# A change to a kernel

A Trainium2 kernel in raw Bass. Each change is traced through the code before it is run; then its result is given, and at the end why.

## The inputs

From the reference program:

~~~python
D_MODEL = 1024
BATCH = 1
SEQ = 512
DEPTH = 1
CHUNK = 64
Q_BLOCK = 128
HEAD_DIM = 64
H_FOX = 8
H_CHK = 8
W_FOX = H_FOX * HEAD_DIM
W_CHK = H_CHK * HEAD_DIM
LEFT_CHUNKS = 8
MAX_REL = 128
N_REL = 2 * MAX_REL + 1
N_BRANCH = 2
D_FF = 4 * D_MODEL
EPS = 1e-6
NEG = -1e30
N_IN = 3 * W_FOX + H_FOX + 3 * W_CHK + N_BRANCH * D_MODEL
SPLITS = tuple(np.cumsum([W_FOX, W_FOX, W_FOX, H_FOX, W_CHK, W_CHK, W_CHK]).tolist())
DEPTH_2 = 2
N_EVEN = (DEPTH_2 + 1) // 2
N_ODD = DEPTH_2 // 2
DN_ALPHA = (2.0 * DEPTH_2) ** 0.25
DN_BETA = (8.0 * DEPTH_2) ** -0.25
LN_EPS = 1e-5
RMS_EPS = 1e-6
GLA_HEADS = 4
GLA_DK = 64
GLA_DV = 128
GLA_GATE_RANK = 16
GLA_TAU = 16.0
GLA_QK = GLA_HEADS * GLA_DK
GLA_V = GLA_HEADS * GLA_DV
GLA_SPLITS = (GLA_QK, GLA_QK, GLA_V, GLA_V, GLA_GATE_RANK)
GLA_IN = sum(GLA_SPLITS)
GLA_OFFSETS = tuple(int(o) for o in np.cumsum(GLA_SPLITS)[:-1])
RW_HEADS = 8
RW_N = 64
RW_W = RW_HEADS * RW_N
RW_DECAY_RANK = 64
RW_A_RANK = 64
RW_GATE_RANK = 160
def setup_inputs(seed=0):
    out = dict(first_inputs(seed))
    for name, value in second_inputs(seed + 1).items():
        if name != "x":
            out[name + "_2"] = value
    return out
def setup_inputs(seed=0):
    import zlib
    import numpy as np
    out = dict(_drawn_inputs(seed))
    spreads = {}
    factors = {'norm1': 7.732,
     'norm2': 3.188,
     'gla_gate_b_2': 7.721,
     'gla_norm_g_2': 8.0,
     'rwkv_w2_2': 2.979,
     'rwkv_a0_2': 8.0,
     'rwkv_k_k_2': 8.0,
     'rwkv_k_a_2': 8.0,
     'rwkv_r_k_2': 3.261,
     'rwkv_ln_g_2': 8.0,
     'rwkv_ln_b_2': 8.0,
     'mla_q_norm_g_2': 8.0,
     'mla_w_q_b_2': 3.131,
     'mla_kv_norm_g_2': 8.0}
    for name, (base, spread) in spreads.items():
        noise = np.random.default_rng([zlib.crc32(name.encode()), seed]).standard_normal(out[name].shape)
        drawn = base * np.exp(spread * noise) if base else spread * noise
        out[name] = __import__('jax').numpy.asarray(drawn.astype(out[name].dtype))
    for name, factor in factors.items():
        out[name] = (out[name] * factor).astype(out[name].dtype)
    return out
~~~

## The kernel

This version passes the check below. Parts that the changes do not touch are left out, as marked.

~~~python
import math
from contextlib import ExitStack
import numpy as np
import concourse.bass as bass
from concourse import mybir
F32 = mybir.dt.float32
F32R = mybir.dt.float32r
BF16 = mybir.dt.bfloat16
I32 = mybir.dt.int32
ACT = mybir.ActivationFunctionType
ALU = mybir.AluOpType
AX = mybir.AxisListType
P = 128
T = 512
D = 1024
KD = D // P
NT = T // P
HD = 64
# ... lines 19 to 28 left out
    def __init__(self, sem):
        self.sem, self.base = sem, 0
    def at(self, n):
        return self.sem, n + self.base
class Chain:
    def __init__(self, eng, signal, before=0):
        self.eng, self.counter, self.before, self.n = eng, signal, before, 0
# ... lines 36 to 40 left out
    def __init__(self, nc, ctx):
        self.nc, self.ctx, self.counters, self.stage_no = nc, ctx, {}, 0
    def sb(self, ctx, name, shape, dtype=F32, side="left"):
        return ctx.enter_context(self.nc.sbuf_tensor(f"{name}_{self.stage_no}", shape, dtype, side=side))
    def alias(self, name, shape, dtype, at):
        return self.nc.alloc_sbuf_tensor_at(f"{name}_{self.stage_no}", shape, dtype, offset=at)
    def ps(self, ctx, name, shape):
        return ctx.enter_context(self.nc.psum_tensor(f"{name}_{self.stage_no}", shape, F32))
    def sig(self, name):
        if name not in self.counters:
            self.counters[name] = Signal(self.ctx.enter_context(self.nc.semaphore(name)))
        return self.counters[name]
    def ended(self, **counts):
        for name, n in counts.items():
            self.counters[name].base += n
        self.stage_no += 1
# ... lines 57 to 61 left out
    nc, ctx = core.nc, core.ctx
    core.x = core.sb(ctx, "x", [P, KD, T])
    core.ident = core.sb(ctx, "ident", [P, P])
    core.ident16 = core.sb(ctx, "ident16", [P, P], BF16)
    core.ones = core.sb(ctx, "ones", [P, P])
    core.mean_ones = core.sb(ctx, "mean_ones", [P, P])
    core.head_ones = core.sb(ctx, "head_ones", [P, P])
    core.centre = core.sb(ctx, "centre", [P, P])
    core.head_ident = core.sb(ctx, "head_ident", [P, HD])
    core.causal_mask = core.sb(ctx, "causal_mask", [P, P], BF16)
    core.chunk_mask = core.sb(ctx, "chunk_mask", [P, P], BF16)
    core.tri = core.sb(ctx, "tri", [P, 3, P])
    core.in_chunk = core.sb(ctx, "in_chunk", [P, CPT, HD])
    core.scan_keep = core.sb(ctx, "scan_keep", [P, T])
    core.pick_pair_head = core.sb(ctx, "pick_pair_head", [P, 4, P])
    core.of_own_chunk = core.sb(ctx, "of_own_chunk", [P, 3, C32])
# ... lines 78 to 88 left out
    places, at = [], 0
# ... lines 90 to 95 left out
    core.places, core.row_tiles = places, -(-at // P)
    core.vec = core.sb(ctx, "vec", [P, core.row_tiles * P])
    core.v = {name: core.vec[:, at:at + n] for name, _, at, n in places}
# ... lines 99 to 139 left out
    core.AH = core.sb(ctx, "act_hi", [P, KD, T], F32R)
    core.AL = core.sb(ctx, "act_lo", [P, KD, T], F32R)
class Span:
    def __init__(self, signal, n):
        self.sem, self.before = signal.sem, signal.base
        signal.base += n
    def at(self, n):
        return self.sem, n + self.before
class Part:
    def __init__(self, g, kt, tiles, pieces, width):
        self.g, self.kt, self.tiles, self.pieces, self.width, self.n = g, kt, tiles, pieces, width, kt * tiles * width
        assert self.n <= KD * P
class Weights:
    LOADS = 3
    def __init__(self, core, ctx):
        self.parts, self.arrivals, self.issued = [], [0] * self.LOADS, 0
        self.raw = [core.sb(ctx, f"w32_{n}", [P, KD * P]) for n in range(self.LOADS)]
        self.landed = [core.sig(f"w_landed{n}") for n in range(self.LOADS)]
        self.hi, self.lo, self.used = core.sig("w_hi_ready"), core.sig("w_lo_ready"), core.sig("w_used")
    def add(self, kt, tiles, pieces, width=P):
# ... lines 160 to 168 left out
        for k0, kt, at, width, src in part.pieces:
# ... lines 170 to 182 left out
    def __init__(self, weights, name, tiles, kt, pieces, group=1):
        self.name, self.tiles, self.kt, self.group = name, tiles, kt, group
        self.parts = [weights.add(kt, min(group, tiles - u), pieces(u)) for u in range(0, tiles, group)]
# ... lines 186 to 192 left out
        last = u % self.group == self.group - 1 or u == self.tiles - 1
        return self.part(u) if k == self.kt - 1 and last else None
    def factors(self, g, s, k):
        (w_hi, w_lo), at = g.split_of(self.part(s.u)), (s.u % self.group * self.kt + k) * P
# ... lines 197 to 199 left out
    def __init__(self, weights, name, kt, pieces, together=1):
        self.name, self.tiles, self.kt, self.group, self.together = name, NT, kt, NT, together
        self.parts = [weights.add(2, 1, pieces(k), T) for k in range(0, kt, 2)]
# ... lines 203 to 213 left out
WHOLE = slice(0, T)
HALVES = (slice(0, T // 2), slice(T // 2, T))
EDGE = 4
class Sub:
    def __init__(self, job, u, cols, group=1):
        self.job, self.u, self.cols, self.group = job, u, cols, group
        self.starts = [job.starts(u, k) if cols.start == 0 else None for k in range(job.kt)]
        self.ends = [job.ends(u, k) if cols.stop == T else None for k in range(job.kt)]
class Gemm:
    BANKS, FEW = 6, 2
    def __init__(self, core, ctx, jobs, norms=(), first_parts=9, slots=5, few_banks=None, bank=None, given=0, few_first=None):
        self.core, self.ctx, self.weights, self.jobs, self.early = core, ctx, core.weights, jobs, first_parts
# ... lines 226 to 229 left out
        self.first, self.end = jobs[0].parts[0].g, jobs[-1].parts[-1].g + 1
        self.subs = []
        tiles = [(j, u) for j in jobs for u in range(j.tiles)]
        starts = {j.name: next(n for n, tile in enumerate(tiles) if tile[0] is j) for j in jobs}
        starts["end"] = len(tiles)
# ... lines 235 to 252 left out
        self.bank = bank or [core.ps(ctx, f"acc{r}", [P, T]) for r in range(self.BANKS)]
        few, before = False, {}
# ... lines 255 to 342 left out
        block = self.ctx.enter_context(self.core.nc.Block())
        @block.sync
        def _(e):
            for hook in hooks:
                hook.sync_first(e)
            w.loads_before(e, self.end + w.LOADS)
        @block.gpsimd
        def _(e):
            for hook in hooks:
                hook.gpsimd_first(e)
            for hook in hooks:
                hook.gpsimd(e)
# ... lines 355 to 414 left out
    def scalar_after(self, e, n):
        return
# ... lines 417 to 432 left out
    def __init__(self, dst, func=None, scale=1.0):
        self.dst, self.func, self.scale = dst, func or ACT.Copy, scale
# ... lines 435 to 451 left out
    def __init__(self, dst, share, shift, first=0):
        self.dst, self.share, self.shift, self.shifted = dst, share, shift, shift.shifted
        self.rest = shift.rest[:, first:first + share.shape[1]]
# ... lines 455 to 465 left out
    def __init__(self, core, ctx, shares, shifted):
        self.shares, self.shifted = shares, shifted
        self.rest = core.sb(ctx, "shift_rest", [P, sum(share.shape[1] for share in shares)])
        self.made = Span(core.sig("shift_made"), 1 + len(shares))
# ... lines 470 to 481 left out
    def __init__(self, core, alpha=1.0, x_ready=always):
        self.x, self.alpha, self.x_ready = core.x, alpha, x_ready
# ... lines 484 to 493 left out
    def __init__(self, r, y, high, low):
        self.r, self.y, self.high, self.low = r, y, high, low
# ... lines 496 to 515 left out
    def __init__(self, gate, y, high, low):
        self.gate, self.y, self.high, self.low = gate, y, high, low
# ... lines 518 to 542 left out
    def __init__(self, gates, y, high, low, gates_ready):
        self.gates, self.y, self.high, self.low, self.gates_ready = gates, y, high, low, gates_ready
# ... lines 545 to 552 left out
        first, second, y = self.gates[:, i, :], self.gates[:, i + KD, :], self.y[:, i % 2, :]
# ... lines 554 to 567 left out
    def __init__(self, core, src, high, low, after=(-1,) * KD):
        self.src, self.high, self.low, self.after = src, high, low, after
        self.hi, self.lo = Span(core.sig("lead_hi"), len(after)), Span(core.sig("lead_lo"), len(after))
    def scalar_after(self, e, n):
        for k, after in enumerate(self.after):
            if after == n:
                e.activation(self.high(k), self.src(k), ACT.Copy).then_inc(self.hi.sem, 1)
    def vector_after(self, e, n):
        for k, after in enumerate(self.after):
# ... lines 577 to 583 left out
    def __init__(self, core, tile, func, after):
        self.tile, self.func, self.after = tile, func, after
        self.done = Span(core.sig("through"), len(after))
    def scalar_after(self, e, n):
        for k, after in enumerate(self.after):
            if after == n:
                e.activation(self.tile(k), self.tile(k), self.func).then_inc(self.done.sem, 1)
# ... lines 591 to 593 left out
    def __init__(self, k, cols, h, after, before):
        self.k, self.cols, self.h, self.after, self.before = k, cols, h, after, before
class Norm(Hook):
    RING, LATE_SQUARES = T * 4, False
    def __init__(self, core, src, n, squares, high=None, low=None, in_place=True, g=None, b=None, eps=0.0, features=D,
                 spans=HALVES, level=(-1, -1), root=(0, 0), scale=(-1, -1), ready=None, readers=(), lane=0, free=None, free_bank=None):
        self.core, self.src, self.n, self.high, self.low, self.in_place = core, src, n, high, low, in_place
        self.g, self.b, self.eps, self.features, self.spans, self.ready = g, b, eps, features, spans, ready
        self.squares, self.level_after, self.root_before = squares, level, root
# ... lines 603 to 635 left out
        bank, at = (self.core.stat_bank[h], T // 2) if self.H == 2 else (self.core.stat_bank[1], 0)
# ... lines 637 to 652 left out
        squares = self.squares_of(q)
# ... lines 654 to 682 left out
        sums, level, at = self.sums_of(h), self.stat_of(h, 0), h * self.quarter
# ... lines 684 to 694 left out
        x, root = self.src(k)[:, self.spans[h]], self.root_of(h)
# ... lines 696 to 749 left out
    def __init__(self, core, mean=(0, 0), centre=(-1, -1), **kinds):
# ... lines 751 to 817 left out
def norm_space(core, ctx, layer_norms=True, at=None, bank=None):
# ... lines 819 to 824 left out
    core.norm_squares = buffer("norm_squares", [P, Norm.RING])
    core.norm_stat = buffer("norm_stat", [P, 2, 3, P])
    if layer_norms:
        core.norm_total = buffer("norm_total", [P, T])
    else:
        core.norm_y = buffer("norm_y", [P, 4, T // 2])
    core.stat_bank = bank or [core.ps(ctx, f"norm_bank{n}", [P, T]) for n in range(2)]
def tile_of(x, at=0):
    return lambda k: x[:, at + k, :]
def operand_of(high, low, at=0):
# ... lines 835 to 1093 left out
    def keep(self, e, t):
        e.wait_ge(*self.turned_x.at(t + 1))
        for half in range(2):
            e.tensor_copy(self.core.x[:, 4 * half:4 * half + 4, t * P:(t + 1) * P],
                          self.raw_banks(t)[half][:, :].rearrange("p (k f) -> p k f", f=P)).then_inc(self.kept_x.sem, 1)
# ... lines 1099 to 1323 left out
class Rope(Hook):
    STEPS = 12
    def __init__(self, core, ctx, A, scratch_at, first):
# ... lines 1327 to 1401 left out
    def table_step(self, e, step):
        ts, stt = e.tensor_scalar, e.scalar_tensor_tensor
        angle, turns, shifted, over = (x[:, :] for x in (self.angle, self.turns, self.shifted, self.over))
# ... lines 1405 to 1431 left out
    def scalar_after(self, e, n):
        if n == self.first + self.STEPS + 1:
            e.wait_ge(*self.made.at(self.STEPS + 1))
            e.activation(self.cosine[:, :], self.shifted[:, :], ACT.Sin).then_inc(self.table.sem, 1)
            e.activation(self.sine[:, :], self.angle[:, :], ACT.Sin, scale=self.sign[:, 0:1]).then_inc(self.table.sem, 1)
class RopeLoad(Hook):
    def __init__(self, rope, free):
        self.rope, self.free = rope, free
# ... lines 1440 to 1442 left out
class RopeFirst(Hook):
    def __init__(self, rope):
        self.rope = rope
    def gpsimd(self, e):
        self.rope.swap(e, 0)
class Results:
    def __init__(self, signal, names):
        self.counter, self.names = signal, list(names)
        self.index = {name: n + 1 for n, name in enumerate(self.names)}
        assert len(self.index) == len(self.names)
        self.marked = 0
    def mark(self, instruction, name):
        assert self.names[self.marked] == name, (self.names[self.marked], name)
        self.marked += 1
        instruction.then_inc(self.counter.sem, 1)
    def at(self, name, it=0, ahead=0):
        return self.counter.at(it * len(self.names) + (ahead * len(self.names) + self.index[name]))
    def before(self, it):
        return self.counter.at(it * len(self.names))
class Named(Span):
    def __init__(self, signal, names):
        super().__init__(signal, len(names))
        self.index, self.marked = {name: n + 1 for n, name in enumerate(names)}, 0
    def mark(self, instruction, name):
        self.marked += 1
        assert self.index[name] == self.marked, (name, self.marked)
        instruction.then_inc(self.sem, 1)
    def of(self, name):
        return self.at(self.index[name])
GLA_HEADS, GLA_RANK, GLA_EXP = 4, 16, 40.0
class Gla(Hook):
    STEP, SPACING = 9.0, 2.5
    def __init__(self, core, ctx, A, first, at, tiles, bank):
# ... lines 1476 to 1492 left out
        pairs, tiles, steps = range(2), range(NT), range(NT + 2)
        each = lambda m, now, names: [f"{s}{m}" for s in names] if 0 <= m < NT else []
# ... lines 1495 to 1515 left out
    def gpsimd(self, e):
        e.wait_ge(*self.free)
        e.dma_start(self.w2[:, :], self.weights).then_inc(self.loaded.sem, 16)
# ... lines 1519 to 1543 left out
    def low_rank_gates(self, e):
        e.wait_ge(*self.loaded.at(16))
# ... lines 1546 to 1550 left out
    def turn_keys(self, e, p):
        e.wait_ge(*self.dve.of(f"kx{p}"))
# ... lines 1553 to 1567 left out
    def updates(self, e, t):
        e.wait_ge(*self.values_there)
        for p in range(2):
            e.wait_ge(*self.pool.of(f"kx{p}{t}"))
            if t:
                e.wait_ge(*self.dve.of(f"S{p}_{4 * t}"))
# ... lines 1574 to 1632 left out
    def decay_sums(self, e, p):
# ... lines 1634 to 1638 left out
        e.wait_ge(*dve.of(f"scan{p}"))
# ... lines 1640 to 1667 left out
    def states(self, e, t):
        for n in range(4 * t + 1, min(4 * t + 5, NCH)):
            for p in range(2):
                e.wait_ge(*self.pe.of(f"U{p}{t}"))
                e.wait_ge(*self.dve.of(f"S{p}_{n - 1}"))
# ... lines 1673 to 1676 left out
    def normalize(self, e, t):
        dve, heads = self.dve, lambda ap: ap.rearrange("p (h f) -> p h f", h=GLA_HEADS)
        total, var, inverse, root = (self.stat[:, t, n, :] for n in range(4))
        e.wait_ge(*self.act.of(f"squareb{t}"))
        dve.mark(e.tensor_reduce(total, heads(self.square[:, :]), AX.X, ALU.add), f"sum{t}")
        e.wait_ge(*dve.of(f"sum{t}"))
# ... lines 1683 to 1686 left out
        if t:
            e.wait_ge(*self.pe.of(f"Y{t - 1}"))
# ... lines 1689 to 1692 left out
        e.wait_ge(*self.act.of(f"root{t}"))
        dve.mark(e.tensor_tensor(heads(self.y[:, :]), heads(self.y[:, :]), spread(root, P, 2), ALU.mult), f"normed{t}")
    def keep(self, e, t):
        e.wait_ge(*self.pe.of(f"Y{t}"))
# ... lines 1697 to 1735 left out
    def roots(self, e, t):
        act = self.act
        e.wait_ge(*self.pe.of(f"O{t}"))
        if t:
            e.wait_ge(*self.dve.of(f"sum{t - 1}"))
        for j in range(2):
            act.mark(e.activation(self.of_half(self.square[:, :], j), self.bank[4 + j][:, 0:2 * P].rearrange("p (h f) -> p h f", h=2),
                                  ACT.Square), f"square{'ab'[j]}{t}")
# ... lines 1744 to 1754 stand in the diff
        for dst, src in ((self.wa[0:HD, :], w2), (self.wa[HD:P, :], a2), (self.g2[:, :], g2[0:P]),
# ... lines 1756 to 1836 stand in the diff
        last_w = core.sb(c, "rw_last_w", [P, PAIRS4, NCH])
# ... lines 1838 to 1848 left out
        block = c.enter_context(nc.Block())
        def bank_of(name):
            return bank[number[name] % BANKS]
        def tiles4(name):
            return bank_of(name)[:, :].rearrange("p (t f) -> p t f", t=NT)
        def own(name, n=0, width=1):
            return bank_of(name)[:, n * P:(n + width) * P].rearrange("p (t w f) -> p t w f", t=NT, f=C32)
        def of_chunks(parts, p, ch):
            return parts[ch // 2][:, p, ch % 2 * NT * HD:(ch % 2 + 1) * NT * HD]
        def taker(name):
            s, p = name.split(".")
            if s[:2] == "MT":
# ... lines 1861 to 1870 stand in the diff
            def decays(p):
                e.wait_ge(*dve.of(f"scan.{p}"))
                pool.mark(e.tensor_tensor(cx[:, :], cw[:, :], decay[:, p, :], ALU.subtract), f"cx.{p}")
            def keys(p):
                e.wait_ge(*dve.of(f"kx.{p}"))
                e.wait_ge(*act.of(f"En.{p}"))
                if p >= 2:
                    e.wait_ge(*pe.of(f"TV.{p - 2}"))
                pool.mark(e.tensor_tensor(kh[p % 2][:, :], k2, En[:, :], ALU.mult), f"kh.{p}")
            def decayed(p):
                e.wait_ge(*dve.of(f"Q.{p}"))
# ... lines 1882 to 1884 left out
                for ch in range(CPT):
                    first = 0 if ch else 1
                    g = of_chunks(G, p, ch).rearrange("p (t k) -> p t k", k=HD)[:, first:, :]
                    e.wait_ge(*dve.of(f"G{ch}.{p}"))
                    last = e.tensor_tensor(g, g, spread(last_w[:, p, CPT * first + ch - 1:NCH - 1:CPT], HD, 2), ALU.mult)
                pool.mark(last, f"G_decayed.{p}")
            def gates(p):
                out = o[:, o_at + p, :]
# ... lines 1893 to 1909 stand in the diff
            def free(name):
# ... lines 1911 to 1913 left out
            def fill(name, emit, *needs):
                free(name)
                for need in needs:
                    e.wait_ge(*need)
                pe.mark(emit(bank_of(name)), name)
# ... lines 1919 to 1927 left out
            def over_chunks(lhsT, rhs, width):
                def emit(b):
# ... lines 1930 to 1948 left out
            def turn(src):
                def emit(b):
                    for t in range(NT):
                        last = e.transpose(b[:, t * P:(t + 1) * P], src[:, t * P:(t + 1) * P], core.ident[:, :])
                    return last
                return emit
            def norm_sums(p):
                if p:
                    e.wait_ge(*dve.of(f"BONUS.{p - 1}"))
                e.wait_ge(*act.of(f"sq.{p}"))
# ... lines 1959 to 1962 left out
            def norm_roots(p):
                e.wait_ge(*act.of(f"root.{p}"))
# ... lines 1965 to 1967 left out
                pe.mark(last, f"ROOT.{p}")
# ... lines 1969 to 1974 stand in the diff
                    free(f"MT{j}.{p}")
                a, b = ar[p % 2][:, 0, :], bh[p % 2]
# ... lines 1977 to 1986 left out
            def level(p, power):
                for j in J:
# ... lines 1989 to 1993 left out
                    both = TX[power.bit_length() % 2 ^ 1]
# ... lines 1995 to 2014 left out
            def begin(p):
                fill(f"TA.{p}", turn(ar[p % 2][:, 0, :]))
                fill(f"TB.{p}", turn(bh[p % 2]))
                e.wait_ge(*dve.of(f"rh.{p}"))
                score_both("BA", p, bh[p % 2])
                e.wait_ge(*pool.of(f"kh.{p}"))
                score_both("KAa", p, kh[p % 2])
            def keys(p):
                score_both("KAb", p, kh[p % 2])
                fill(f"TK.{p}", turn(kh[p % 2]))
                fill(f"TV.{p}", turn(rw[:, 8 + p, :]))
            def values(p):
                e.wait_ge(*act.of(f"TV.{p}"))
                for j in J:
                    def emit(b):
                        for t in range(NT):
                            last = e.matmul(b[:, t * HD:(t + 1) * HD], ka[j][:, t, 0, :], tok_v[:, t, HD * j:HD * j + HD],
                                            start=True, stop=True)
                        return last
# ... lines 2034 to 2038 left out
            def queries(p):
                def emit(b):
# ... lines 2041 to 2052 left out
            def outputs(p):
                def emit(b):
# ... lines 2055 to 2062 left out
            def step(pair):
                tail, chain, ahead = pair(0), pair(1), pair(2)
# ... lines 2065 to 2074 left out
                if ahead is not None:
                    norm_sums(ahead)
                if tail is not None:
                    values(tail)
# ... lines 2079 to 2084 stand in the diff
                if tail is not None:
                    queries(tail)
                if ahead is not None:
                    norm_roots(ahead)
# ... lines 2089 to 2093 left out
                    additions(tail)
                if ahead is not None:
# ... lines 2096 to 2118 stand in the diff
                dve.mark(e.reciprocal(norm[:, 1, :], norm[:, 0, :]), f"inverse.{p}")
            def keys(p):
                e.wait_ge(*pe.of(f"ROOT.{p}"))
                dve.mark(tt(kk, kk, ready_bank[:, :], ALU.mult), f"kk.{p}")
                e.wait_ge(*act.of(f"Ex.{p}"))
                e.wait_ge(*dve.of(f"kk.{p}"))
# ... lines 2125 to 2128 left out
                e.wait_ge(*act.of(f"En.{p}"))
                e.wait_ge(*dve.of(f"bb.{p}"))
                dve.mark(tt(bh[p % 2][:, :], kk, En[:, :], ALU.mult), f"bh.{p}")
            def queries(p):
# ... lines 2133 to 2135 left out
                e.wait_ge(*pe.of(f"BONUS.{p}"))
                dve.mark(tt(o[:, o_at + p, :], ready_bank[:, :], rw[:, 8 + p, :], ALU.mult), f"BONUS.{p}")
            def matrices(p):
                for j in J:
                    TX = TXs[p % 2][j]
# ... lines 2141 to 2143 left out
                for j in J:
                    TX = TXs[p % 2][j]
                    e.wait_ge(*dve.of(f"T{j}.{p}"))
                    dve.mark(tt(TX[1][:, :, 1, :], TX[0][:, :, 0, :], spread(ident, NT), ALU.add), f"X1{j}.{p}")
            def squares(p):
                for j in J:
                    e.wait_ge(*pe.of(f"T2{j}.{p}"))
                    dve.mark(e.tensor_copy(TXs[p % 2][j][1][:, :, 0, :], own(f"T2{j}.{p}")[:, :, 0, :]), f"T2{j}.{p}")
# ... lines 2152 to 2176 left out
            def keep_queries(p):
                e.wait_ge(*pe.of(f"Q.{p}"))
# ... lines 2179 to 2186 left out
            def step(pair):
                tail, chain, ahead = pair(0), pair(1), pair(2)
# ... lines 2189 to 2193 left out
                if chain is not None:
                    squares(chain)
# ... lines 2196 to 2209 stand in the diff
                if tail is not None:
                    keep_queries(tail)
                if ahead is not None:
                    keys(ahead)
                if tail is not None:
                    keep_transitions(tail)
                if chain is not None:
# ... lines 2217 to 2222 stand in the diff
            def keep(name, dst, src):
                e.wait_ge(*pe.of(name))
                act.mark(e.activation(dst, src, ACT.Copy), name)
            def powers(p, power, dst):
# ... lines 2227 to 2232 stand in the diff
                e.wait_ge(*dve.of(f"kk0.{p}"))
                act.mark(e.activation(t_sq[:, :], kk, ACT.Square), f"sq.{p}")
            def exponentials(p):
                if p:
# ... lines 2237 to 2246 stand in the diff
            def begin(p):
                e.wait_ge(*pe.of(f"TA.{p}"))
                e.activation(av[0][:, :, 0:HD], tiles4(f"TA.{p}")[:, :, 0:HD], ACT.Copy)
                keep(f"TA.{p}", av[1][:, :, 0:HD], tiles4(f"TA.{p}")[:, :, HD:P])
                keep(f"TB.{p}", tok_b[:, :, :], tiles4(f"TB.{p}"))
            def keys(p):
                keep(f"TK.{p}", tok_k[:, :, :], tiles4(f"TK.{p}"))
                keep(f"TV.{p}", tok_v[:, :, :], tiles4(f"TV.{p}"))
# ... lines 2255 to 2264 left out
            def step(pair):
                tail, chain, ahead = pair(0), pair(1), pair(2)
# ... lines 2267 to 2278 left out
                if ahead is not None:
                    exponentials(ahead)
# ... lines 2281 to 2286 stand in the diff
                if ahead is not None:
# ... lines 2288 to 2293 stand in the diff
    CENTRE, VAR, ROOT = (0.75, 1.75, 2.75, 3.75), (1.25, 2.25, 3.25, 4.25), (3.5, 4.0, 4.75, 5.5)
    def __init__(self, core, o, y, q, G, S, gate, squares, stat, early, bank):
        self.core, self.o, self.y, self.q, self.G, self.S, self.gate = core, o, y, q, G, S, gate
        self.squares, self.stat, self.early = squares, stat, early
# ... lines 2298 to 2321 left out
    def pairs(self, bank):
        return bank[:, :].rearrange("p (n f) -> p n f", n=4)
    def steps(self, n):
# ... lines 2325 to 2355 left out
    def tensor(self, e, a, b):
# ... lines 2357 to 2364 left out
        for t in range(NT):
            if a <= self.VAR[t] < b:
                e.wait_ge(*self.act.of(f"sq{t}"))
# ... lines 2368 to 2373 left out
        for t in range(NT):
            if a <= self.ROOT[t] < b:
                e.wait_ge(*self.act.of(f"root{t}"))
# ... lines 2377 to 2386 left out
    def add_outputs(self, e, t):
        cols = slice(0 if t else C32, P)
        y = self.tile(self.y, t)[:, :, cols]
        e.wait_ge(*self.pe.of(f"Y{CPT * t + CPT - 1}"))
# ... lines 2391 to 2397 left out
    def finish(self, e, t):
        y, out = self.tile(self.y, t), self.o[:, 4:8, t * P:(t + 1) * P]
        e.wait_ge(*self.pe.of(f"root{t}"))
# ... lines 2401 to 2406 left out
    def low(self, e, t):
# ... lines 2408 to 2476 left out
    def root(self, e, t):
        e.wait_ge(*self.dve.of(f"inverse{t}"))
        self.act.mark(e.activation(self.stat_of(2, t), self.stat_of(1, t), ACT.Sqrt), f"root{t}")
# ... lines 2480 to 2483 left out
    def scalar_after(self, e, n):
        if n == -1:
            self.g.split_high(e, self.part(0))
            for k in range(4):
                self.act.mark(e.activation(self.core.AH[:, k, :], self.o[:, k, :], ACT.Copy), f"lead{k}")
# ... lines 2489 to 2522 left out
class Early(Keep):
    def __init__(self, states, alpha):
        super().__init__(lambda u: states.early[:, u % 2, :], scale=1.0 / alpha)
        self.states = states
# ... lines 2527 to 2530 left out
def output_stage(core, src, out):
    nc = core.nc
    with ExitStack() as c:
# ... lines 2534 to 2536 left out
        block = c.enter_context(nc.Block())
# ... lines 2538 to 2540 left out
        def _(e):
# ... lines 2542 to 2549 left out
        def _(e):
            for n, (t, h) in enumerate(halves):
# ... lines 2552 to 2554 left out
                e.activation(rows[:, t % 2, h * T:(h + 1) * T], bank[n % 4][:, :], ACT.Copy).then_inc(copied.sem, 1)
        @block.sync
        def _(e):
# ... lines 2558 to 2564 left out
MLA_H, MLA_Q, MLA_KV, ROPE = 16, 768, 256, 32
# ... lines 2566 to 2568 left out
def plan(core, A):
    w, jobs = core.weights, core.jobs
    w_in, fox = A["w_in"][0], 3 * 4 * P
    chk, gate = fox + 8, fox + 8 + 3 * 4 * P
    def add(name, tiles, kt, pieces, group=1):
        jobs[name] = Job(w, name, tiles, kt, pieces, group)
    def heads(view, kt, tile, first, width, group=1):
        each = P // width
# ... lines 2577 to 2630 left out
def first_attentions(core, ctx, A, scratch, o, o_at, wide, wide_at):
# ... lines 2632 to 2676 left out
    first, second = g.start_of(J["chk_q"]), g.start_of(J["gates"])
# ... lines 2678 to 2683 left out
def mix_and_ffn(core, ctx, A, o, o_at, wide, wide_at):
# ... lines 2685 to 2710 left out
        J[f"up{c}"].bind(act, lambda e, s, k: norm2.wait(e, s, k), ReluSquared(r, y, tile_of(hid_hi), tile_of(hid_lo)))
        J[f"down{c}"].bind(operand_of(hid_hi, hid_lo), hidden_ready(J[f"up{c}"]), Residual(core))
# ... lines 2713 to 2719 stand in the diff
    J["glr"].bind(act, normed, Keep(tile_of(wide, 15)))
    J["gla_qk"].bind(act, normed, Keep(tile_of(wide, 8)))
    J["gla_v"].bind(act, always, Keep(tile_of(v)))
    J["gla_gate"].bind(act, always, Keep(tile_of(gate)))
    J["rw"].bind(act, always, KeepShifted(tile_of(wide), core.v["mu"], shift))
# ... lines 2725 to 2730 left out
    final = rms_between(core, g, "glr", J["down3"], core.v["final"], True)
    there = lambda name, u: g.act_of(g.last_sub(J[name], u))
# ... lines 2733 to 2738 stand in the diff
class SwigluFfn:
    def __init__(self, core, ctx, layer, o, hid_hi, hid_lo, mixed=None):
# ... lines 2741 to 2771 left out
def even_out_to_mla(core, ctx, A, o):
# ... lines 2773 to 2785 left out
    decay, rate, gate, G_second = core.recurrent
# ... lines 2787 to 2809 left out
    scale = (HD + ROPE) ** -0.5
# ... lines 2811 to 2889 left out
def recurrence(core, o):
    rw = core.wide
    with ExitStack() as r:
        at = core.nc.sbuf_base
        activations(core, r)
# ... lines 2895 to 2901 stand in the diff
    with ExitStack() as p:
        even_out_to_mla(core, p, A, o)
    core.free_wide.close()
    with ExitStack() as p:
        activations(core, p)
        odd_out(core, p, o)
def transformer_program(nc, A, out):
    with ExitStack() as ctx:
        core = Core(nc, ctx)
        scratch = nc.dram_tensor("rel_scratch", (8, EXTENDED), F32, kind="Internal").ap()
# ... lines 2912 to 2934 left out
~~~

## The check

Each version is built for the chip and then run in the instruction-level simulator with its race detector on. The run must end, and the outputs must be finite and agree with the reference within bounds. A version can fail by a data race, a semaphore race, a deadlock, NaN or inf, wrong values, a read of memory that it has not written, or a refusal by the build. The simulator fills memory that was never written with NaN and refuses most reads of bytes that still belong to an earlier tile.

## Change 1, to the kernel above

~~~diff
--- before.py
+++ after.py
@@ -1744,11 +1744,16 @@
         e.wait_ge(*self.dve.of(f"inverse{t}"))
         act.mark(e.activation(self.stat[:, t, 3, :], self.stat[:, t, 2, :], ACT.Sqrt), f"root{t}")
 class LowRank(Hook):
-    def __init__(self, core, A, at):
+    def __init__(self, core, ctx, A, at):
+        self.core, self.end = core, at + 3 * T * 4
+        self.warm, self.warmed = core.sb(ctx, "rw_warm", [P, 1]), Span(core.sig("rwp_warmed"), 1)
         self.wa, self.g2 = (core.alias(s, [P, T], F32, at + n * T * 4) for n, s in enumerate(("rw_wa", "rw_g2")))
         self.g2_tail = core.alias("rw_g2_tail", [32, T], F32, at + 2 * T * 4)
         self.sources = A["rwkv_w2_2"][0], A["rwkv_a2_2"][0], A["rwkv_g2_2"][0]
         self.loaded = Span(core.sig("rwp_loaded"), 64)
+    def scalar_after(self, e, n):
+        if n == self.last - 1:
+            e.activation(self.warm[:, :], self.core.ones[:, 0:1], ACT.Tanh).then_inc(self.warmed.sem, 1)
     def gpsimd(self, e):
         w2, a2, g2 = self.sources
         e.wait_ge(*self.free)
@@ -1756,81 +1761,47 @@
                          (self.g2_tail[:, :], g2[P:P + 32])):
             e.dma_start(dst, src).then_inc(self.loaded.sem, 16)
 RW_DECAY, RW_GN_EPS = 0.6065306597126334, 64e-5
-def rwkv_prepare_stage(core, rw, decay, rate, gate):
-    nc = core.nc
-    pairs = range(4)
-    dve_names = [f"decay{p}" for p in pairs]
-    act_names = ["tanh", "low_a", "sig13", "sig14"] + [f"{s}{p}" for p in pairs for s in ("w", "a", "g")]
-    pe_names = [f"{s}{p}" for p in pairs for s in ("W", "A", "G")]
-    with ExitStack() as c:
-        wa, g2, g2_tail, loaded = core.low_rank.wa, core.low_rank.g2, core.low_rank.g2_tail, core.low_rank.loaded
-        low = core.sb(c, "low_rank", [P, 3, T])
-        bank = [core.ps(c, f"rwp_bank{n}", [P, T]) for n in range(6)]
-        dve, act, pe = (Results(core.sig(f"rwp_{s}"), n) for s, n in
-                        (("dve", dve_names), ("act", act_names), ("pe", pe_names)))
-        block = c.enter_context(nc.Block())
-        @block.vector
-        def _(e):
-            for p in pairs:
-                e.wait_ge(*act.at(f"w{p}"))
-                dve.mark(e.tensor_scalar(decay[:, p, :], decay[:, p, :], -RW_DECAY, None, ALU.mult), f"decay{p}")
-        @block.scalar
-        def _(e):
-            act.mark(e.activation(low[0:HD, 0, :], rw[0:HD, 12, :], ACT.Tanh), "tanh")
-            act.mark(e.activation(low[HD:P, 0, :], rw[HD:P, 12, :], ACT.Copy), "low_a")
-            act.mark(e.activation(low[:, 1, :], rw[:, 13, :], ACT.Sigmoid), "sig13")
-            act.mark(e.activation(low[0:32, 2, :], rw[96:P, 14, :], ACT.Sigmoid), "sig14")
-            for p in pairs:
-                b = 3 * (p % 2)
-                e.wait_ge(*pe.at(f"W{p}"))
-                act.mark(e.activation(decay[:, p, :], bank[b][:, :], ACT.Sigmoid, bias=core.v["w0"][:, p:p + 1]), f"w{p}")
-                e.wait_ge(*pe.at(f"A{p}"))
-                act.mark(e.activation(rate[:, p, :], bank[b + 1][:, :], ACT.Sigmoid, bias=core.v["a0"][:, p:p + 1]), f"a{p}")
-                e.wait_ge(*pe.at(f"G{p}"))
-                act.mark(e.activation(gate[:, p, :], bank[b + 2][:, :], ACT.Copy), f"g{p}")
-        @block.tensor
-        def _(e):
-            e.wait_ge(*loaded.at(64))
-            e.wait_ge(*act.at("sig14"))
-            for p in pairs:
-                cols, b = slice(p * P, (p + 1) * P), 3 * (p % 2)
-                if p >= 2:
-                    e.wait_ge(*act.at(f"g{p - 2}"))
-                pe.mark(e.matmul(bank[b][:, :], wa[0:HD, cols], low[0:HD, 0, :], start=True, stop=True), f"W{p}")
-                pe.mark(e.matmul(bank[b + 1][:, :], wa[HD:P, cols], low[HD:P, 0, :], start=True, stop=True), f"A{p}")
-                e.matmul(bank[b + 2][:, :], g2[:, cols], low[:, 1, :], start=True, stop=False)
-                pe.mark(e.matmul(bank[b + 2][:, :], g2_tail[:, cols], low[0:32, 2, :], start=False, stop=True), f"G{p}")
-    core.ended(rwp_dve=len(dve_names), rwp_act=len(act_names), rwp_pe=len(pe_names))
 def rwkv_chunks_stage(core, rw, decay, rate, gate, o, o_at, G, F, at):
     nc = core.nc
     J, PAIRS4 = range(2), 4
     both = lambda *names: [f"{s}{j}" for j in J for s in names]
     each = lambda s: [f"{s}{ch}" for ch in range(CPT)]
-    def in_order(*pieces):
-        return [f"{name}.{n + ahead}" for n in range(-2, PAIRS4) for ahead, names in pieces if 0 <= n + ahead < PAIRS4
-                for name in names]
+    def in_order(*pieces, first=(), second=()):
+        steps = [[f"{name}.{n + ahead}" for ahead, names in pieces if 0 <= n + ahead < PAIRS4 for name in names]
+                 for n in range(-1, PAIRS4)]
+        return list(first) + steps[0] + list(second) + sum(steps[1:], [])
+    low_of = lambda *pairs: [f"{s}.{p}" for p in pairs for s in ("LW", "LA")]
     pe_names = in_order((1, ["MT0", "MT1"]), (0, ["TA", "TB"] + both("BA") + both("KAa")), (1, both("M2", "T2")),
                         (0, both("KAb") + ["TK", "TV"]), (1, both("M4", "TX4")), (2, ["NORM"]), (0, both("AV")),
-                        (1, both("M8", "TX8")), (0, both("P")), (1, both("M16", "X8")), (0, ["Q"]), (2, ["ROOT"]),
-                        (0, each("G")), (1, both("X16")), (0, each("F")), (2, ["BONUS"]), (0, ["Y"]))
+                        (1, both("M8", "TX8")), (0, ["LG"] + both("P")), (1, both("M16", "X8")), (0, ["Q"]), (2, ["ROOT"]),
+                        (0, each("G")), (1, both("X16")), (0, each("F")), (2, ["BONUS"]), (0, ["Y"]),
+                        first=low_of(0, 1) + ["NORM.0", "ROOT.0", "BONUS.0"], second=low_of(2, 3))
     dve_names = in_order((1, both("M", "T") + both("X1")), (0, both("BA") + both("KAa")), (1, both("T2")), (0, both("KAb")),
                          (2, ["kk0", "t"]), (1, both("T4", "X2")), (2, ["kx", "scan"]), (1, both("T8", "X4")),
                          (2, ["last", "NORM", "inverse"]), (1, both("X8")), (0, ["Q"]), (2, ["kk", "ah", "bb", "bh"]),
-                         (0, each("G")), (1, both("X16")), (2, ["rk", "rh", "BONUS"]))
+                         (0, each("G")), (1, both("X16")), (2, ["rk", "rh", "BONUS"]),
+                         first=["low_a"] + [f"{s}.0" for s in ("kk0", "NORM", "inverse", "scan", "t", "kx", "last", "kk", "ah",
+                                                               "bb", "bh", "rk", "rh", "BONUS")])
     act_names = in_order((0, ["TA", "TB"]), (1, both("M2")), (0, ["TK", "TV"]), (2, ["sq"]), (1, both("M4")), (0, both("AV")),
-                         (2, ["Ew", "En", "Ex"]), (1, both("M8")), (0, both("P")), (1, both("M16")), (2, ["root"]),
-                         (0, each("F") + ["Y"]))
-    pool_names = in_order((1, ["shifted", "gated", "gate"]), (2, ["cx", "kh"]), (0, ["q_decayed", "G_decayed"]))
+                         (2, ["Ew", "En", "Ex"]), (1, both("M8")), (0, ["LG"] + both("P")), (1, both("M16")), (2, ["root"]),
+                         (0, each("F") + ["Y"]),
+                         first=["tanh", "sq.0"] + low_of(0, 1) + [f"{s}.0" for s in ("root", "Ew", "En", "Ex")],
+                         second=["sig13", "sig14"] + low_of(2, 3))
+    pool_names = in_order((0, ["shifted", "gated", "gate"]), (2, ["cx", "kh"]), (0, ["q_decayed", "G_decayed"]),
+                          first=["cx.0", "kh.0"])
     fills = [name for name in pe_names if name.split(".")[0] not in ("NORM", "ROOT", "BONUS")]
     number = {name: n for n, name in enumerate(fills)}
     BANKS = 7
     with ExitStack() as c:
+        core.sb(c, "rw_low_rank_gap", [P, (core.low_rank.end - core.nc.sbuf_base) // 4])
         def here(name, shape):
             nonlocal at
             at += math.prod(shape[1:]) * 4
             return core.alias(name, shape, F32, at - math.prod(shape[1:]) * 4)
         cw, cx, En, Ew, t_sq = (here(f"rw_{s}", [P, T]) for s in ("cw", "cx", "En", "Ew", "sq"))
-        kk, k2 = rw[:, 12, :], rw[:, 13, :]
+        kk, k2 = (core.sb(c, f"rw_{s}", [P, T])[:, :] for s in ("kk", "k2"))
+        low = core.sb(c, "rw_low", [P, 3, T])
+        wa, g2, g2_tail, loaded = core.low_rank.wa, core.low_rank.g2, core.low_rank.g2_tail, core.low_rank.loaded
         bh, kh = ([here(f"rw_{s}{n}", [P, T]) for n in range(2)] for s in ("bh", "kh"))
         ar = [here(f"rw_ar{n}", [P, 2, T]) for n in range(2)]
         norm = core.sb(c, "rw_norm", [P, 3, P])
@@ -1861,10 +1832,10 @@
                 return dve.of(f"T{s[2:]}.{p}")
             if s[:2] == "TX":
                 return dve.of(f"X{int(s[2]) // 2}{s[3:]}.{p}")
-            by_act = s[0] in "MFPY" or s[:2] in ("TA", "TB", "TK", "TV", "AV")
+            by_act = s[0] in "LMFPY" or s[:2] in ("TA", "TB", "TK", "TV", "AV")
             return (act if by_act else dve).of(name)
         def over_steps(step):
-            for n in range(-2, PAIRS4):
+            for n in range(-1, PAIRS4):
                 step(lambda ahead: n + ahead if 0 <= n + ahead < PAIRS4 else None)
         @block.gpsimd
         def _(e):
@@ -1893,17 +1864,20 @@
                 e.wait_ge(*dve.of(f"BONUS.{p}"))
                 pool.mark(e.tensor_scalar(out, out, core.v["rln_b"][:, p:p + 1], None, ALU.add), f"shifted.{p}")
                 e.wait_ge(*pool.of(f"shifted.{p}"))
+                e.wait_ge(*act.of(f"LG.{p}"))
                 pool.mark(e.tensor_tensor(out, out, gate[:, p, :], ALU.mult), f"gated.{p}")
                 e.wait_ge(*pool.of(f"gated.{p}"))
                 pool.mark(e.tensor_scalar(gate[:, p, :], gate[:, p, :], core.v["rln_g"][:, p:p + 1], None, ALU.mult), f"gate.{p}")
             def step(pair):
-                if pair(1) is not None:
-                    gates(pair(1))
+                if pair(0) is not None:
+                    gates(pair(0))
                 if pair(2) is not None:
                     decays(pair(2))
                     keys(pair(2))
                 if pair(0) is not None:
                     decayed(pair(0))
+            decays(0)
+            keys(0)
             over_steps(step)
         @block.tensor
         def _(e):
@@ -1969,6 +1943,16 @@
             def bonus_sums(p):
                 e.wait_ge(*dve.of(f"rk.{p}"))
                 pe.mark(e.matmul(ready_bank[:, :], core.head_ones[:, :], t_sq[:, :], start=True, stop=True), f"BONUS.{p}")
+            def rates(p):
+                for s, rows in (("LW", slice(0, HD)), ("LA", slice(HD, P))):
+                    fill(f"{s}.{p}", lambda b: e.matmul(b[:, :], wa[rows, p * P:(p + 1) * P], low[rows, 0, :],
+                                                        start=True, stop=True))
+            def gates(p):
+                cols = slice(p * P, (p + 1) * P)
+                def emit(b):
+                    e.matmul(b[:, :], g2[:, cols], low[:, 1, :], start=True, stop=False)
+                    return e.matmul(b[:, :], g2_tail[:, cols], low[0:32, 2, :], start=False, stop=True)
+                fill(f"LG.{p}", emit, act.of("sig14"))
             def chunk_products(p):
                 e.wait_ge(*dve.of(f"bh.{p}"))
                 for j in J:
@@ -2079,6 +2063,7 @@
                 if chain is not None:
                     level(chain, 4)
                 if tail is not None:
+                    gates(tail)
                     solve(tail)
                 if chain is not None:
                     level(chain, 8)
@@ -2096,23 +2081,39 @@
                     bonus_sums(ahead)
                 if tail is not None:
                     outputs(tail)
+                else:
+                    rates(2)
+                    rates(3)
+            e.wait_ge(*loaded.at(64))
+            e.wait_ge(*act.of("tanh"))
+            e.wait_ge(*dve.of("low_a"))
+            rates(0)
+            rates(1)
+            norm_sums(0)
+            norm_roots(0)
+            bonus_sums(0)
             over_steps(step)
         @block.vector
         def _(e):
             tt, ts, stt = e.tensor_tensor, e.tensor_scalar, e.scalar_tensor_tensor
             mask_T, mask_M, ident = (core.of_own_chunk[:, n, :] for n in range(3))
-            def key_products(p):
+            def keys_alone(p):
                 dve.mark(ts(kk, rw[:, 4 + p, :], core.v["k_k"][:, p:p + 1], None, ALU.mult), f"kk0.{p}")
+            def key_rates(p):
+                e.wait_ge(*act.of(f"LA.{p}"))
                 if p:
                     e.wait_ge(*pool.of(f"kh.{p - 1}"))
                 dve.mark(ts(k2, rate[:, p, :], -1.0, core.v["k_a"][:, p:p + 1], ALU.add, ALU.mult), f"t.{p}")
-            def decays(p):
+            def key_products(p):
                 e.wait_ge(*dve.of(f"t.{p}"))
                 dve.mark(stt(out=k2, in0=k2, scalar=1.0, in1=rw[:, 4 + p, :], op0=ALU.add, op1=ALU.mult), f"kx.{p}")
+            def decays(p):
+                e.wait_ge(*act.of(f"LW.{p}"))
                 dve.mark(e.tensor_tensor_scan(cw[:, :], core.scan_keep[:, :], decay[:, p, :], 0.0, ALU.mult, ALU.add), f"scan.{p}")
-            def key_norm(p):
+            def last_decays(p):
                 e.wait_ge(*act.of(f"Ew.{p}"))
                 dve.mark(e.tensor_copy(last_w[:, p, :], Ew[:, C32 - 1:T:C32]), f"last.{p}")
+            def key_norm(p):
                 e.wait_ge(*pe.of(f"NORM.{p}"))
                 dve.mark(ts(norm[:, 0, :], ready_bank[:, 0:P], 1e-24, None, ALU.max), f"NORM.{p}")
                 e.wait_ge(*dve.of(f"NORM.{p}"))
@@ -2196,14 +2197,17 @@
                 if tail is not None:
                     key_masks(tail, 1)
                 if ahead is not None:
-                    key_products(ahead)
+                    keys_alone(ahead)
+                    key_rates(ahead)
                 if chain is not None:
                     level(chain, 2)
                 if ahead is not None:
+                    key_products(ahead)
                     decays(ahead)
                 if chain is not None:
                     level(chain, 4)
                 if ahead is not None:
+                    last_decays(ahead)
                     key_norm(ahead)
                 if chain is not None:
                     last_levels(chain, 8)
@@ -2217,6 +2221,15 @@
                     last_levels(chain, 16)
                 if ahead is not None:
                     queries(ahead)
+            dve.mark(e.tensor_copy(low[HD:P, 0, :], rw[HD:P, 12, :]), "low_a")
+            keys_alone(0)
+            key_norm(0)
+            decays(0)
+            key_rates(0)
+            key_products(0)
+            last_decays(0)
+            keys(0)
+            queries(0)
             over_steps(step)
         @block.scalar
         def _(e):
@@ -2227,6 +2240,11 @@
                 for j in J:
                     name = f"M{power}{j}.{p}"
                     keep(name, Ms[j][dst][:, :, :], own(name)[:, :, 0, :])
+            def rates(p):
+                for s, dst, bias in (("LW", decay, "w0"), ("LA", rate, "a0")):
+                    e.wait_ge(*pe.of(f"{s}.{p}"))
+                    act.mark(e.activation(dst[:, p, :], bank_of(f"{s}.{p}")[:, :], ACT.Sigmoid, bias=core.v[bias][:, p:p + 1]),
+                             f"{s}.{p}")
             def squares(p):
                 if p:
                     e.wait_ge(*pe.of(f"BONUS.{p - 1}"))
@@ -2237,10 +2255,10 @@
                     e.wait_ge(*dve.of(f"rh.{p - 1}"))
                     e.wait_ge(*pool.of(f"kh.{p - 1}"))
                 e.wait_ge(*dve.of(f"scan.{p}"))
-                act.mark(e.activation(Ew[:, :], cw[:, :], ACT.Exp), f"Ew.{p}")
-                act.mark(e.activation(En[:, :], cw[:, :], ACT.Exp, scale=-1.0), f"En.{p}")
+                act.mark(e.activation(Ew[:, :], cw[:, :], ACT.Exp, scale=-RW_DECAY), f"Ew.{p}")
+                act.mark(e.activation(En[:, :], cw[:, :], ACT.Exp, scale=RW_DECAY), f"En.{p}")
                 e.wait_ge(*pool.of(f"cx.{p}"))
-                act.mark(e.activation(cx[:, :], cx[:, :], ACT.Exp), f"Ex.{p}")
+                act.mark(e.activation(cx[:, :], cx[:, :], ACT.Exp, scale=-RW_DECAY), f"Ex.{p}")
             def root(p):
                 e.wait_ge(*dve.of(f"inverse.{p}"))
                 act.mark(e.activation(norm[:, 2, :], norm[:, 1, :], ACT.Sqrt), f"root.{p}")
@@ -2281,6 +2299,7 @@
                 if chain is not None:
                     powers(chain, 8, 1)
                 if tail is not None:
+                    keep(f"LG.{tail}", gate[:, tail, :], bank_of(f"LG.{tail}")[:, :])
                     solutions(tail)
                 if chain is not None:
                     powers(chain, 16, 0)
@@ -2288,6 +2307,17 @@
                     root(ahead)
                 if tail is not None:
                     finish(tail)
+                else:
+                    act.mark(e.activation(low[:, 1, :], rw[:, 13, :], ACT.Sigmoid), "sig13")
+                    act.mark(e.activation(low[0:32, 2, :], rw[96:P, 14, :], ACT.Sigmoid), "sig14")
+                    rates(2)
+                    rates(3)
+            act.mark(e.activation(low[0:HD, 0, :], rw[0:HD, 12, :], ACT.Tanh), "tanh")
+            squares(0)
+            rates(0)
+            rates(1)
+            root(0)
+            exponentials(0)
             over_steps(step)
 class States(Hook):
     ROOM = 3
@@ -2713,7 +2743,7 @@
     v = core.alias("gla_v", [P, NT, T], F32, hid_at + 5 * 2 * T * 4)
     gate_at = nc.sbuf_base
     gate = core.sb(ctx, "gla_gate", [P, NT, T])
-    core.low_rank = LowRank(core, A, gate_at)
+    core.low_rank = LowRank(core, ctx, A, gate_at)
     shift = Shift(core, ctx, (core.v["mu"], core.v["mu_tail"]), core.alias("shifted", [P, 2, T], F32, tmp_at + 2 * T * 4))
     def normed(e, s, k):
         final.wait(e, s, k)
@@ -2733,6 +2763,7 @@
     gla = Gla(core, ctx, A, g.start_of(J["gla_v"]), (hid_at, tmp_at, o_at + 4 * T * 4, wide_at + 12 * T * 4),
               (tile_of(wide, 8), tile_of(wide, 10), wide[:, 15, :], v, gate, o), bank[2:8])
     gla.ready(g.dve_of(g.last_sub(J["branch"], 2 * KD - 1)), final, there("glr", 0), there("gla_qk", 3), there("gla_v", NT - 1), there("gla_gate", NT - 1))
+    core.low_rank.last = len(g.subs) - 1
     core.low_rank.free = gla.dve.of(f"yb{NT - 1}")
     g.run(lead, sigmoids, norm2, final, shift, gla, core.low_rank)
     core.stage_no += 1
@@ -2895,7 +2926,7 @@
         core.recurrent_at = core.nc.sbuf_base
         core.recurrent = decay, rate, gate, G_second = [core.sb(r, f"rw_{s}", [P, 4, T]) for s in
                                                         ("decay", "rate", "gate", "G_second")]
-        rwkv_prepare_stage(core, rw, decay, rate, gate)
+        core.stage_no += 1
         rwkv_chunks_stage(core, rw, decay, rate, gate, o, 4, [rw[:, 8:12, :], G_second], [rw[:, 4:8, :], rate], at)
 def second_block(core, A, o):
     recurrence(core, o)
~~~

### Trace

1. Hunks in order.
 - `LowRank` takes `ctx`, adds `rw_warm` [P,1] and signal `rwp_warmed`, and issues a Tanh at `n == self.last - 1`.
 - `rwkv_prepare_stage` is removed, with its six PSUM banks, its `low_rank` tile and its three signals.
 - `in_order` now spans n = -1..3, with `first` and `second` lists. The names LW, LA and LG are added, and pool's `shifted, gated, gate` move from ahead 1 to ahead 0.
 - `rw_low_rank_gap`, private `kk` and `k2`, and `low` [P,3,T] are allocated.
 - `taker` gains "L", and `over_steps` starts at -1.
 - Pool: `gates` waits for `LG`, runs for pair(0), and `decays(0)`, `keys(0)` come first.
 - PE: `rates`, `gates` and a prologue.
 - DVE: the key and decay functions are split, with a prologue.
 - ACT: `rates`, the exponential scales, the `LG` keep and a prologue.
 - The caller sets `low_rank.last` and replaces the prepare call by `stage_no += 1`.

2. Does the warm-up access something illegal? It reads `core.ones[:, 0:1]`, an SBUF constant, and writes its own column. Tanh on ACT with SBUF operands is legal. Nobody reads `warm`, and nothing waits on `rwp_warmed`, so its one increment harms no wait.

3. Which waits left with the removed block? `loaded.at(64)` reappears before PE's `rates(0)`. `act.at("sig14")` splits into waits on `tanh`, on `low_a`, and on `act.of("sig14")` inside PE `gates`; `sig13` precedes `sig14` on ACT and the counter covers both. The bank reuse wait `g{p-2}` becomes `free(name)`. The `decay` scaling by -0.6065 moves into the Exp scales: Ew and Ex use `-RW_DECAY`, En uses `RW_DECAY`. The scan is linear and `cx = cw - decay` is linear, so the values agree.

4. Do the prologues agree with their name lists? DVE issues low_a, kk0, NORM, inverse, scan, t, kx, last, then `keys(0)` and `queries(0)`; the list reads the same. ACT issues tanh, sq.0, LW.0, LA.0, LW.1, LA.1, root, Ew, En, Ex, again as listed. Pool issues cx.0, kh.0. PE issues LW.0, LA.0, LW.1, LA.1, NORM.0, ROOT.0, BONUS.0. The `mark` order holds in all four.

5. Can the prologue block? DVE reaches `kk0.0` without waiting for another engine; ACT's sq.0 follows; PE's LW.0 needs tanh and low_a; ACT's LW.0 frees DVE's scan.0; NORM.0 leads to inverse.0, and that to root.0 and ROOT.0. Pool's cx.0 needs scan.0 and precedes ACT's Ex.0. Pool's kh.0 needs kx.0 and En.0. There are no `gates` on Pool yet, so everything drains.

6. Step n = -1: tail None, chain 0, ahead 1. Pool: `pair(0)` is None, so it goes straight to cx.1, kh.1. ACT's Ex.1 waits for cx.1, which arrives. PE ends with LW.2, LA.2, LW.3, LA.3. With 7 banks and CPT = 4, seven fills before LW.2 is a chain level fill (TX81), already taken by DVE; LA.2 follows M160, taken by ACT's `powers(chain, 16, 0)` before its `rates(2)`. ACT emits sig13, sig14 and the four rates. This trip finishes. Pool's counter, relative to its base, is 4: cx.0, kh.0, cx.1, kh.1.

7. Step n = 0: tail 0, chain 1, ahead 2. Pool's program is `if pair(0) is not None: gates(pair(0))`, then `decays(pair(2))`. So `gates(0)` comes first: it waits for DVE BONUS.0 (prologue, met), marks shifted.0 (counter 5), waits for itself, and then meets the new line `e.wait_ge(*act.of(f"LG.{p}"))`, that is LG.0. cx.2 stands behind it as entry 8: shifted.0 = 5, gated.0 = 6, gate.0 = 7, cx.2 = 8.

8. When does ACT issue LG.0? Its step runs `if ahead is not None: exponentials(ahead)`, then `powers(chain, 8, 1)`, then `keep(f"LG.{tail}", ...)`. The name list agrees: `(2, ["Ew", "En", "Ex"]), (1, both("M8")), (0, ["LG"] + both("P"))`. Hence Ex.2 comes before LG.0 in ACT's program.

9. What does Ex.2 need? Inside `exponentials(2)`, after Ew and En, stands `e.wait_ge(*pool.of(f"cx.{p}"))`, cx.2, a count of 8. Pool holds 5 and cannot pass the LG.0 wait. ACT cannot reach LG.0 until cx.2. The loop is Pool(LG.0) → ACT(Ex.2) → Pool(cx.2). Could another mark satisfy either wait? The pool counter advances only by Pool's own marks, and act's only by ACT's. Each block waits in its own program order: the waits are on the instruction streams themselves.

10. Was this loop there before the diff? Earlier `gates(pair(1))` waited only for DVE BONUS, and the gate values came from a finished stage; the ACT dependence is new. Moving to pair(0) does not help, since LG.0 is produced mid-step after the exponentials of pair 2. The DVE side adds no escape: scan.2 is available, because LW.2 was made in the previous step.

11. Remaining places. PE LG.0 waits for sig14, met. A steady trip's Q fill takes LG's bank seven later, after ACT's keep, consistent with "L" in `taker`. `rate[:, p]` is overwritten by F only for the same pair, after LA.p and its readers. The 3·T·4-byte aliases of `low_rank` are guarded by `rw_low_rank_gap`; its size depends on `sbuf_base`, whose total cannot be formed from the printed lines. `kk`, `k2` add 4 KiB and `low` 6 KiB per partition, while the old `low_rank` (6 KiB) is gone.

12. Is an earlier failure at hand? `low` writers precede readers: tanh and low_a before PE `rates`, sig13 and sig14 before LG. `low[0:32, 2, :]` from `rw[96:P, 14, :]` is the operand shape of the removed code, a 32-partition block at a quadrant start. DVE's low_a keeps partitions 64 to 127 on both sides. No unordered access is seen in the prologue or in step -1.

13. Weighing: the Pool/ACT cycle at n = 0 is certain on every schedule and is met before any output. Space is the only rival and is unsupported. The forecast is a deadlock, with Pool waiting for LG.0 and ACT waiting for cx.2.

Verdict before the run: it deadlocks (chance of passing: 3 in 100).

### Result

The version deadlocked.

~~~text
DeadlockException: Deadlock detected!
simulate(): machine quiescent with 20 timeline(s) still parked — deadlock:
  core 0 I-10115: parked on SemWait { wait: SyncWait { sync_type: semaphore, id: 176, ant_name: Some("rw_act"), wait_mode: sem_ge_imm, wait_value: Some(44), wait_reg: None }, receive_overhead_ns: 12 }
  core 0 I-12015: parked on SemWait { wait: SyncWait { sync_type: semaphore, id: 177, ant_name: Some("rw_pe"), wait_mode: sem_ge_imm, wait_value: Some(66), wait_reg: None }, receive_overhead_ns: 11 }
  core 0 I-12317: parked on SemWait { wait: SyncWait { sync_type: semaphore, id: 178, ant_name: Some("rw_pool"), wait_mode: sem_ge_imm, wait_value: Some(8), wait_reg: None }, receive_overhead_ns: 8 }
[cut]
~~~

## Trying a fix

Steps 7 to 9 hold. The wait for `rw_pool` 8 is ACT's for cx.2. `rw_act` 44 (M80.1, PE) and `rw_pe` 66 (X80.1, DVE) are knock-on waits; Pool's wait for LG.0, count 46, is in no printed line of the cut message. Pool must issue cx.2 first.

~~~diff
--- before.py
+++ after.py
@@ -1788,5 +1788,5 @@
                          first=["tanh", "sq.0"] + low_of(0, 1) + [f"{s}.0" for s in ("root", "Ew", "En", "Ex")],
                          second=["sig13", "sig14"] + low_of(2, 3))
-    pool_names = in_order((0, ["shifted", "gated", "gate"]), (2, ["cx", "kh"]), (0, ["q_decayed", "G_decayed"]),
+    pool_names = in_order((2, ["cx", "kh"]), (0, ["shifted", "gated", "gate"]), (0, ["q_decayed", "G_decayed"]),
                           first=["cx.0", "kh.0"])
     fills = [name for name in pe_names if name.split(".")[0] not in ("NORM", "ROOT", "BONUS")]
@@ -1870,10 +1870,9 @@
                 pool.mark(e.tensor_scalar(gate[:, p, :], gate[:, p, :], core.v["rln_g"][:, p:p + 1], None, ALU.mult), f"gate.{p}")
             def step(pair):
-                if pair(0) is not None:
-                    gates(pair(0))
                 if pair(2) is not None:
                     decays(pair(2))
                     keys(pair(2))
                 if pair(0) is not None:
+                    gates(pair(0))
                     decayed(pair(0))
             decays(0)
~~~

cx.2 becomes Pool's count 5 and needs only scan.2. kh.2 needs kx.2, En.2 and TV.0, none of which waits for the gates. ACT then passes Ex.2 and reaches LG.0; pair 3 is cured likewise. `pool_names` moves with the code, so `mark` agrees. The gates still precede `decayed`, whose wait for Q comes later than LG anyway. A race in later steps, hidden so far by the deadlock, is the remaining risk. Chance of passing: 86 in 100.

The patched version passed the check.

The run confirms the new order for all pairs, in the simulator only; the patched version was not run on a chip. The patch cures the cycle and keeps the merged low-rank work. It gives up only that `gates` may run ahead of Pool's `cx` and `kh` of the pair two ahead. Giving `rw_act` 44 to PE and `rw_pe` 66 to DVE rests partly on left-out lines, so it is likely, not shown.

## Why change 1 failed

The deciding rule is that a wait blocks the later instructions of its engine: the Trainium skill's page on PSUM calls the ScalarE, VectorE and GpSimdE queues strict FIFO.

Before the change, Pool's `gates` had no wait on ACT, because the gate values came from a stage that had ended.

A chip would hang too (not run), since the Trainium skill's page on debugging hangs names an unsatisfiable set of semaphore waits as a cause.

The trace in hindsight. The forecast of a deadlock was right, and steps 7 to 9 decided it. Step 10 is false in "waited only for DVE BONUS": the old `gates` also waited for `pool.of(f"shifted.{p}")` and `pool.of(f"gated.{p}")`. These are Pool's own earlier marks, so the cycle is untouched. Step 11's statement about F writing `rate[:, p]` rests on left-out lines, and so does step 6's value CPT = 4. The message supports steps 5 and 6, since the run got as far as ACT's wait for `cx.2`. The patched version settles the space doubt of step 11, as it keeps those allocations.

To carry over. When a change makes one engine wait for another's mid-step result, list both engines' waits in program order for the first step where tail and ahead pairs are both active, and check that nothing the producer needs first stands behind the new wait.
